# A change to a kernel

A Trainium2 kernel in Tile for eight cores. Each change is traced through the code before it is run; then its result is given, and at the end why.

## The inputs

From the reference program:

~~~python
D_MODEL = 1024
BATCH = 1
SEQ = 1024
DEPTH = 1
N_MIXERS = 2
N_HGRN = (DEPTH + N_MIXERS - 1) // N_MIXERS
N_CONV = DEPTH // N_MIXERS
HGRN_EXPAND = 128
HGRN_HEADS = D_MODEL // HGRN_EXPAND
HGRN_DK = HGRN_EXPAND
HGRN_FDIM = HGRN_HEADS * HGRN_DK
HGRN_DV = D_MODEL // HGRN_HEADS
HGRN_CHUNK = 64
CONV_WIDTH = 31
FFN_CONV_WIDTH = 3
D_FF = 2816
N_MOD = 6
EPS = 1e-6
kernel_name = "hybrid_hgrn2_conformer_convffn_adaln"
_drawn_inputs = setup_float32
def setup_float32(seed: int = 0) -> dict:
    key = jax.random.key(0)
    ks = jax.random.split(key, 24)
    D, F = D_MODEL, D_FF
    nrm = lambda k, shape, s: jax.random.normal(k, shape, jnp.float32) * s
    return {
        "x": nrm(ks[0], (BATCH, SEQ, D), 1.0),
        "c": nrm(ks[1], (BATCH, D), 1.0),
        "ada_w": nrm(ks[2], (DEPTH, D, N_MOD * D), 0.5 * D ** -0.5),
        "ada_b": nrm(ks[3], (DEPTH, N_MOD * D), 0.02),
        "pre_mix_g": 1.0 + nrm(ks[4], (DEPTH, D), 0.02),
        "post_mix_g": 1.0 + nrm(ks[5], (DEPTH, D), 0.02),
        "pre_ffn_g": 1.0 + nrm(ks[6], (DEPTH, D), 0.02),
        "post_ffn_g": 1.0 + nrm(ks[7], (DEPTH, D), 0.02),
        "hgrn_w_in": nrm(ks[8], (N_HGRN, D, 2 * HGRN_FDIM + 2 * D), D ** -0.5),
        "hgrn_lb_logits": nrm(ks[9], (DEPTH + 1, HGRN_FDIM), 1.0),
        "hgrn_gnorm_g": 1.0 + nrm(ks[10], (N_HGRN, HGRN_DV), 0.02),
        "hgrn_w_out": nrm(ks[11], (N_HGRN, D, D), D ** -0.5),
        "conv_w_in": nrm(ks[12], (N_CONV, D, 2 * D), D ** -0.5),
        "conv_b_in": nrm(ks[13], (N_CONV, 2 * D), 0.02),
        "conv_dw_w": nrm(ks[14], (N_CONV, CONV_WIDTH, D), CONV_WIDTH ** -0.5),
        "conv_dw_b": nrm(ks[15], (N_CONV, D), 0.02),
        "conv_ln_g": 1.0 + nrm(ks[16], (N_CONV, D), 0.02),
        "conv_ln_b": nrm(ks[17], (N_CONV, D), 0.02),
        "conv_w_out": nrm(ks[18], (N_CONV, D, D), D ** -0.5),
        "conv_b_out": nrm(ks[19], (N_CONV, D), 0.02),
        "ffn_w_up": nrm(ks[20], (DEPTH, D, 2 * F), D ** -0.5),
        "ffn_dw_w": nrm(ks[21], (DEPTH, FFN_CONV_WIDTH, 2 * F), FFN_CONV_WIDTH ** -0.5),
        "ffn_dw_b": nrm(ks[22], (DEPTH, 2 * F), 0.02),
        "ffn_w_down": nrm(ks[23], (DEPTH, F, D), F ** -0.5),
    }
def setup_float32(seed=0):
    import zlib
    import numpy as np
    out = dict(_drawn_inputs(seed))
    spreads = {}
    factors = {'pre_mix_g': 7.453,
     'post_mix_g': 8.0,
     'pre_ffn_g': 20.739,
     'post_ffn_g': 34.09,
     'hgrn_gnorm_g': 8.0,
     'ffn_dw_b': 21.505}
    for name, (base, spread) in spreads.items():
        noise = np.random.default_rng([zlib.crc32(name.encode()), seed]).standard_normal(out[name].shape)
        drawn = base * np.exp(spread * noise) if base else spread * noise
        out[name] = __import__('jax').numpy.asarray(drawn.astype(out[name].dtype))
    for name, factor in factors.items():
        out[name] = (out[name] * factor).astype(out[name].dtype)
    return out
def setup_inputs():
    return {k: jnp.asarray(v).astype(jnp.bfloat16) for k, v in setup_float32(0).items()}
~~~

## The kernel

This version passes the check below.

~~~python
from concourse import mybir
import concourse.bass as bass
dt = mybir.dt
BF, F32 = dt.bfloat16, dt.float32
ACT = mybir.ActivationFunctionType
ALU = mybir.AluOpType
EPS = 1e-6
GROUP = [list(range(8))]
def input_shard_spec():
    return {}
def bc(ap, axis, n):
    ap = ap.unsqueeze(axis)
    shape = list(ap.shape)
    shape[axis] = n
    return ap.to_broadcast(shape)
def kernel(tc, ins, outs):
    nc = tc.nc
    v, s, g, t, sp = nc.vector, nc.scalar, nc.gpsimd, nc.tensor, nc.sync
    x = ins["x"][0]
    ada = ins["ada_w"][0]
    w_in = ins["hgrn_w_in"][0]
    wu_d = ins["ffn_w_up"][0]
    wd_d = ins["ffn_w_down"][0]
    out = outs[0][0]
    act = s.activation
    pid = sp.partition_id()
    pid_v = v.partition_id()
    P = tc.sbuf_pool(name="P", bufs=1)
    p = P.__enter__()
    PS = tc.psum_pool(name="PS", bufs=1)
    ps = PS.__enter__()
    M = tc.sbuf_pool(name="M", bufs=1)
    m = M.__enter__()
    def pst(shape, dty, name, tag):
        return ps.tile(shape, dty, name=name, tag=tag, bufs={"pj": 3, "kv": 2}.get(tag, 1))
    def dep(inst, prev, cls):
        tc.add_manual_dep(inst.ins, prev.ins.name, mybir.DependencyInfo(cls, mybir.DependencyReason.DATA), reason="order")
        return inst
    def after(inst, prev):
        return dep(inst, prev, mybir.DependencyClass.NoSync)
    dma_chain = []
    def wload(dst, src, gate=None, depth=2):
        d = sp.dma_start(out=dst, in_=src)
        if gate is not None:
            dep(d, gate, mybir.DependencyClass.Sync)
        elif len(dma_chain) >= depth:
            dep(d, dma_chain[-depth], mybir.DependencyClass.Sync)
        dma_chain.append(d)
    NLE = "natural_log_exp_and_others"
    tab0 = s.preload_act_table_set(NLE)
    xr = m.tile([128, 1024], BF, name="xr")
    xh = m.tile([32, 1024], BF, name="xh")
    xn = m.tile([128, 1024], BF, name="xn")
    xnT = [m.tile([128, 4, 128], BF, name=f"xnT{i}") for i in range(2)]
    for h in range(2):
        sp.dma_start(out=xr[h * 64 : (h + 1) * 64, :], in_=x[bass.ds(pid * 64 + h * 512, 64), :])
    crow = p.tile([1, 128], BF, name="crow")
    sp.dma_start(out=crow[:], in_=ins["c"][0][bass.ds(pid * 128, 128)].unsqueeze(0))
    adaA = m.tile([128, 2048], BF, name="adaA")
    sp.dma_start(out=adaA[:], in_=ada[bass.ds(pid * 128, 128), 0:2048])
    adaB = m.tile([128, 4096], BF, name="adaB")
    w4 = [m.tile([128, 8, 128], BF, name=f"w4_{n}") for n in range(4)]
    def w4src(n):
        return w_in[:, bass.ds(pid * 128 + n * 1024, 128)].rearrange("(k p) c -> p k c", p=128)
    rowA = p.tile([112, 128], BF, name="rowA")
    rowB = p.tile([88, 128], BF, name="rowB")
    rowC = p.tile([59, 128], BF, name="rowC")
    dww = ins["ffn_dw_w"][0]
    def rows(dst, lo, src, eng):
        n = src.shape[0] // 128
        eng.dma_start(out=dst[lo : lo + n, :], in_=src.rearrange("(k p) -> k p", p=128))
    sp.dma_start(out=rowC[57:59, :], in_=ins["hgrn_lb_logits"][:, bass.ds(pid * 128, 128)])
    sp.dma_start(out=w4[1][:], in_=w4src(1))
    sp.dma_start(out=w4[0][:], in_=w4src(0))
    ident = p.tile([128, 128], BF, name="ident")
    v.memset(ident[:], 1.0)
    g.affine_select(out=ident[:], in_=ident[:], pattern=[[-1, 128]], compare_op=ALU.is_equal, fill=0.0, base=0, channel_multiplier=1)
    rows(rowC, 0, ins["ada_b"][0], g)
    rows(rowC, 48, ins["pre_mix_g"][0], g)
    rows(rowC, 56, ins["hgrn_gnorm_g"][0], g)
    g.dma_start(out=xh[:], in_=x.rearrange("(b t) d -> b t d", t=64)[:, 62:64, :])
    rows(rowA, 0, ins["post_mix_g"][0], g)
    rows(rowA, 8, ins["pre_ffn_g"][0], g)
    rows(rowA, 16, ins["post_ffn_g"][0], g)
    rows(rowA, 24, ins["ffn_dw_b"][0], g)
    rows(rowA, 68, dww[2], g)
    rows(rowB, 0, dww[0], g)
    rows(rowB, 44, dww[1], g)
    hT = [m.tile([128, 8, 4, 2, 64], BF, name=f"hT{i}") for i in range(2)]
    def tl(name, dty=BF, shape=(128, 512)):
        return m.tile(list(shape), dty, name=name, bufs=2)
    th = [tl("th", F32) for _ in range(2)]
    lf = [tl("lf", F32) for _ in range(2)]
    epst = p.tile([128, 1], F32, name="epst")
    v.memset(epst[:], EPS)
    one1 = p.tile([1, 1], BF, name="one1")
    v.memset(one1[:], 1.0)
    ones = p.tile([128, 128], BF, name="ones")
    v.memset(ones[:], 1.0)
    hmask = p.tile([128, 16], BF, name="hmask")
    v.memset(hmask[:], 1.0)
    v.memset(hmask[:, 0:2], 0.0)
    MS = tc.manual_schedule(engines={mybir.EngineType.PE})
    MS.__enter__()
    cps = pst([128, 1], F32, "cps", "tp")
    t.matmul(cps[:], crow[:], one1[:], start=True, stop=True)
    cT = p.tile([128, 2], F32, name="cT")
    v.tensor_copy(cT[:, 0:1], cps[:])
    v.tensor_scalar(cT[:, 1:2], cps[:], -80.0, None, ALU.max)
    ce = p.tile([128, 1], F32, name="ce")
    after(act(ce[:], cT[:, 1:2], ACT.Exp, scale=-1.0), tab0)
    v.tensor_scalar(ce[:], ce[:], 1.0, None, ALU.add)
    v.reciprocal(ce[:], ce[:])
    cond = p.tile([128, 1], BF, name="cond")
    v.tensor_mul(cond[:], cT[:, 0:1], ce[:])
    def matvec(adat, nj, name, tag="tp", prev=None):
        mp = pst([128, nj], F32, name + "ps", tag)
        for j in range(nj):
            a = t.matmul(mp[:, j : j + 1], adat[:, j * 128 : (j + 1) * 128], cond[:], start=True, stop=True)
            if prev is not None and j == 0:
                after(a, prev)
        mine = p.tile([128, nj], F32, name=name)
        v.tensor_copy(mine[:], mp[:])
        return mine, p.tile([128, 8, nj], F32, name=name + "e")
    m1, m1e = matvec(adaA, 16, "mod1")
    ssx = m.tile([128, 3], F32, name="ssx")
    jx = xn
    after(act(jx[:, 0:512], xr[:, 0:512], ACT.Square, accum_out=ssx[:, 0:1]), tab0)
    v.scalar_tensor_tensor(jx[:, 512:1024], xr[:, 512:1024], 1.0, xr[:, 512:1024], ALU.mult, ALU.mult, accum_out=ssx[:, 1:2])
    v.tensor_add(ssx[:, 2:3], ssx[:, 0:1], ssx[:, 1:2])
    act(ssx[:, 2:3], ssx[:, 2:3], ACT.Ln, bias=epst[:], scale=1.0 / 1024)
    act(ssx[:, 2:3], ssx[:, 2:3], ACT.Exp, scale=-0.5)
    v.tensor_scalar(xn[:], xr[:], ssx[:, 2:3], None, ALU.mult)
    xnp = pst([128, 8, 128], BF, "xnp", "pj")
    for k in range(8):
        lastT = t.transpose(xnp[:, k, :], xn[:, k * 128 : (k + 1) * 128], ident[:])
    v.tensor_copy(xnT[0][:], xnp[:, 0:4, :])
    s.copy(xnT[1][:], xnp[:, 4:8, :])
    def modsum(every, nj, off, name):
        mod = p.tile([128, nj], F32, name=name + "s")
        v.tensor_reduce(mod[:], every[:].rearrange("p r j -> p j r"), mybir.AxisListType.X, ALU.add)
        v.tensor_add(mod[:], mod[:], pC[:, off : off + nj])
        return mod
    def bcast(cc, dst, srct, sem):
        return cc.remote_dma_broadcast_einops(dst, srct, remote_sem=sem, repeat="R p f -> S p R f")
    hTf = [hT[i][:].rearrange("p r k h t -> p r (k h t)") for i in range(2)]
    with tc.collective(replica_groups=GROUP, shared_outs=[m1e[:], hT[0][:], hT[1][:]], sems=3, stream="ag") as cc:
        n0 = bcast(cc, m1e[:], m1[:], cc.sems[0])
        n1 = bcast(cc, hTf[0], xnT[0][:].rearrange("p k t -> p (k t)"), cc.sems[1])
        n2 = bcast(cc, hTf[1], xnT[1][:].rearrange("p k t -> p (k t)"), cc.sems[2])
        cc.wait_inc(cc.sems[0], n0, acquire=[m1e[:]])
        cc.wait_inc(cc.sems[1], n1, acquire=[hT[0][:]])
        cc.wait_inc(cc.sems[2], n2, acquire=[hT[1][:]])
    pC = p.tile([128, 59], F32, name="pC")
    tpc = pst([128, 59], BF, "tpc", "tp")
    t.transpose(tpc[:], rowC[:], ident[0:59, 0:59])
    v.tensor_copy(pC[:], tpc[:])
    xT = [p.tile([128, 8, 66], BF, name=f"xT{h}") for h in range(2)]
    xp = pst([128, 8, 128], BF, "xp", "op")
    for k in range(8):
        (t.transpose(xp[:, k, :], xr[:, k * 128 : (k + 1) * 128], ident[:]))
    for h in range(2):
        s.copy(xT[h][:, :, 2:66], xp[:, :, h * 64 : (h + 1) * 64])
    def warmup(n):
        warm = pst([128, 512], F32, "warm", "op")
        for i in range(n):
            t.matmul(warm[:], ones[:], xr[:, 0:512], start=True, stop=True)
    warmup(4)
    mod1 = modsum(m1e, 16, 0, "mod1")
    G1 = p.tile([128, 8], F32, name="G1")
    v.scalar_tensor_tensor(G1[:], mod1[:, 8:16], 1.0, pC[:, 48:56], ALU.add, ALU.mult)
    sh1 = p.tile([128, 8], BF, name="sh1")
    v.tensor_copy(sh1[:], mod1[:, 0:8])
    pbias = [p.tile([128, 1], F32, name=f"pbias{n}") for n in range(4)]
    def prep(n):
        br = pst([128, 1], F32, "br", "tp" if n % 2 else "ao")
        for k in range(8):
            t.matmul(br[:], w4[n][:, k, :], sh1[:, k : k + 1], start=(k == 0), stop=(k == 7))
        if n == 1:
            v.tensor_scalar(pbias[n][:], br[:], 0.5, None, ALU.mult)
        else:
            v.tensor_copy(pbias[n][:], br[:])
        if n >= 3:
            return g.tensor_mul(w4[n][:], w4[n][:], bc(G1[:], 2, 128))
        for k in range(8):
            last = v.tensor_scalar(w4[n][:, k, :], w4[n][:, k, :], G1[:, k : k + 1], None, ALU.mult)
        return last
    gate = prep(1)
    gate0 = prep(0)
    wload(w4[2][:], w4src(2), gate=gate)
    wload(w4[3][:], w4src(3))
    wload(adaB[:], ada[bass.ds(pid * 128, 128), 2048:6144])
    wo = p.tile([128, 8, 1024], BF, name="wo", tag="wo")
    for k in range(0, 8, 2):
        wload(wo[:, k : k + 2, :], ins["hgrn_w_out"][0, k * 128 : (k + 2) * 128, :].rearrange("(k p) c -> p k c", p=128))
    wu0 = p.tile([128, 8, 2, 1408], BF, name="wu0")
    CG = [(0, 256), (256, 512), (512, 768), (768, 1024), (1024, 1408)]
    def load_wu(w, base):
        for lo, hi in CG:
            for ab in range(2):
                c0_ = ab * 2816 + base
                wload(w[:, :, ab, lo:hi], wu_d[:, c0_ + lo : c0_ + hi].rearrange("(k p) c -> p k c", p=128))
    wu0_pieces = [(ab, lo, hi) for lo, hi in CG for ab in range(2)]
    def wu0_load(n0, n1, gate=None):
        for i, (ab, lo, hi) in enumerate(wu0_pieces[n0:n1]):
            wload(
                wu0[:, :, ab, lo:hi],
                wu_d[:, ab * 2816 + lo : ab * 2816 + hi].rearrange("(k p) c -> p k c", p=128),
                gate=gate if i == 0 else None,
            )
    wu0_load(0, 5)
    amask = m.tile([128, 128], BF, name="amask")
    smask = m.tile([128, 512], BF, name="smask")
    atm = [m.tile([128, 4, 128], BF, name=f"atm{h}") for h in range(2)]
    kis = [[m.tile([128, 8, 64], BF, name=f"ki{h}_{i}") for i in range(1, 4)] for h in range(2)]
    send = [m.tile([128, 8, 66], BF, name=f"send{h}") for h in range(2)]
    identf = p.tile([128, 128], F32, name="identf")
    g.memset(amask[:], 1.0)
    g.affine_select(out=amask[:], in_=amask[:], pattern=[[1, 128]], compare_op=ALU.is_ge, fill=0.0, base=0, channel_multiplier=-1)
    g.affine_select(out=amask[:, 64:128], in_=amask[:, 64:128], pattern=[[0, 64]], compare_op=ALU.is_ge, fill=0.0, base=-64, channel_multiplier=1)
    g.memset(smask[:], 1.0)
    g.memset(smask[:].rearrange("p (c l) -> p c l", l=64)[:, :, 0:1], 0.0)
    for h in range(2):
        g.memset(atm[h][:], 0.0)
        for i in range(2):
            g.memset(kis[h][i][:], 0.0)
    g.memset(send[0][:, 0, 0:2], 0.0)
    g.tensor_copy(identf[:], ident[:])
    lb = p.tile([128, 4], F32, name="lb")
    after(v.tensor_sub(lb[:, 0:1], pC[:, 58:59], pC[:, 57:58]), gate)
    v.tensor_scalar(lb[:, 0:1], lb[:, 0:1], 80.0, None, ALU.min)
    lastexp = act(lb[:, 0:1], lb[:, 0:1], ACT.Exp)
    v.tensor_scalar(lb[:, 0:1], lb[:, 0:1], 1.0, None, ALU.add)
    v.reciprocal(lb[:, 0:1], lb[:, 0:1])
    v.tensor_scalar(lb[:, 0:1], lb[:, 0:1], 4.54e-5, None, ALU.max)
    v.tensor_scalar(lb[:, 1:2], lb[:, 0:1], -0.5, 0.5, ALU.mult, ALU.add)
    v.tensor_scalar(lb[:, 2:3], lb[:, 0:1], 0.5, 0.5, ALU.mult, ALU.add)
    v.tensor_scalar(lb[:, 3:4], lb[:, 1:2], -1.0, None, ALU.mult)
    c1, c0, c1n = lb[:, 1:2], lb[:, 2:3], lb[:, 3:4]
    gn = p.tile([128, 1], F32, name="gn")
    v.tensor_copy(gn[:], pC[:, 56:57])
    vt = m.tile([128, 8, 128], BF, name="vt")
    S32 = []
    S16 = [m.tile([128, 4, 128], BF, name=f"S16_{i}", bufs=1) for i in range(4)]
    def proj_k(pp, n, h, k0):
        for k in range(k0, k0 + 4):
            t.matmul(pp[:], w4[n][:, k, :], hT[k // 4][:, :, k % 4, h, :], start=(k == 0), stop=(k == 7))
    def proj(n, h):
        pp = pst([128, 512], F32, "pj", "pj")
        proj_k(pp, n, h, 0)
        proj_k(pp, n, h, 4)
        return pp
    def vproj(h):
        pv = proj(2, h)
        vT = tl("qe")
        s.copy(vT[:], pv[:])
        return vT
    def vtrans(h, vT):
        vp = pst([128, 4, 128], BF, "vp", "tp")
        for b in range(4):
            t.transpose(vp[:, b, :], vT[:, b * 128 : (b + 1) * 128], ident[:])
        v.tensor_copy(vt[:, 4 * h : 4 * h + 4, :], vp[:])
    pf = [pst([128, 512], F32, "pj", "pj") for h in range(2)]
    warmup(3)
    for h in range(2):
        proj_k(pf[h], 1, h, 0)
    xhp = pst([128, 8, 32], BF, "xhp", "op")
    for k in range(8):
        (t.transpose(xhp[:, k, :], xh[:, k * 128 : (k + 1) * 128], ident[0:32, 0:32]))
    xhs = p.tile([128, 8, 34], BF, name="xhs")
    v.memset(xhs[:, :, 0:2], 0.0)
    (v.tensor_copy(xhs[:, :, 2:34], xhp[:]))
    for h in range(2):
        (v.tensor_copy(xT[h][:, :, 0:2], xhs[:, :, bass.ds(pid_v * 2 + 16 * h, 2)]))
    hm = p.tile([128, 2], BF, name="hm")
    v.tensor_copy(hm[:], hmask[:, bass.ds(pid_v * 2, 2)])
    pA = p.tile([128, 112], F32, name="pA")
    pB = p.tile([128, 88], F32, name="pB")
    for src, dst, n in ((rowA, pA, 112), (rowB, pB, 88)):
        tp = pst([128, 112], BF, "rps", "kv")
        (t.transpose(tp[:, 0:n], src[:], ident[0:n, 0:n]))
        (v.tensor_copy(dst[:], tp[:, 0:n]))
    warmup(1)
    for h in range(2):
        proj_k(pf[h], 1, h, 4)
    T = {}
    offs = {1: 0, 2: 2, 3: 5}
    oR = [p.tile([128, 8, 66], BF, name=f"oR{h}") for h in range(2)]
    S32 = []
    def tanh(key, src):
        T[key] = tl("th" if key[0] == "f" else "thq", F32)
        return act(T[key][:], src[:], ACT.Tanh, scale=0.5, bias=pbias[1][:])
    def lnf(h):
        T["lf", h] = tl("lf", F32)
        act(T["lf", h][:], T["f", h][:], ACT.Ln, scale=c1, bias=c0)
    def kk(h):
        T["kk", h] = tl("kk")
        v.tensor_scalar(T["kk", h][:], T["f", h][:], c1n, c1, ALU.mult, ALU.add)
    def scan(h):
        T["b", h] = tl("bcum", F32)
        v.tensor_tensor_scan(T["b", h][:], smask[:], T["lf", h][:], 0.0, ALU.mult, ALU.add)
    def esub(h):
        b16 = T["b", h][:].rearrange("p (c l) -> p c l", l=16)
        T["e", h] = tl("lf", F32)
        v.tensor_sub(T["e", h][:].rearrange("p (c l) -> p c l", l=16), b16, bc(b16[:, :, 7], 2, 16))
    def xfac(h):
        b4 = T["b", h][:].rearrange("p (c j l) -> p c j l", j=4, l=16)
        r = b4[:, :, :, 7]
        X = tl("X", F32, (128, 8, 18))
        for i in (1, 2, 3):
            v.tensor_sub(X[:, :, offs[i] : offs[i] + i + 1], bc(r[:, :, i], 2, i + 1), r[:, :, 0 : i + 1])
        v.tensor_copy(X[:, :, 9:13], r)
        v.tensor_sub(X[:, :, 13:17], bc(b4[:, :, 3, 15], 2, 4), r)
        v.tensor_copy(X[:, :, 17], b4[:, :, 3, 15])
        T["X", h] = X
    def exps(h):
        T["ke", h], T["E", h], T["qe", h] = tl("ke"), tl("E", F32, (128, 8, 18)), tl("qe")
        act(T["ke", h][:], T["e", h][:], ACT.Exp, scale=-1.0)
        act(T["E", h][:], T["X", h][:], ACT.Exp)
        act(T["qe", h][:], T["e", h][:], ACT.Exp)
    def silu(src, name, h):
        T[name, h] = tl(name)
        act(T[name, h][:], src[:], ACT.Silu, bias=pbias[0 if name == "qs" else 3][:])
    def v4(ap):
        return ap.rearrange("p (c j l) -> p c j l", j=4, l=16)
    def ktm(h):
        T["kt", h] = tl("kt")
        v.tensor_mul(T["kt", h][:], T["kk", h][:], T["ke", h][:])
    def kendm(h):
        T["kend", h] = tl("kend")
        v.tensor_mul(v4(T["kend", h][:]), v4(T["kt", h][:]), bc(T["E", h][:, :, 13:17], 3, 16))
    def qtm(h):
        T["qt", h] = tl("qt")
        v.tensor_mul(T["qt", h][:], T["qs", h][:], T["qe", h][:])
    def qim(h):
        T["qi", h] = tl("qi")
        g.tensor_mul(v4(T["qi", h][:]), v4(T["qt", h][:]), bc(T["E", h][:, :, 9:13], 3, 16))
    def kim(h, i, eng):
        eng.tensor_mul(
            kis[h][i - 1][:].rearrange("p c (j l) -> p c j l", l=16)[:, :, 0 : i + 1, :],
            v4(T["kt", h][:])[:, :, 0 : i + 1, :],
            bc(T["E", h][:, :, offs[i] : offs[i] + i + 1], 3, 16),
        )
    def vcopy(h, pv):
        T["vT", h] = tl("qe")
        act(T["vT", h][:], pv[:], ACT.Identity, bias=pbias[2][:])
    def vtr(h):
        vp = pst([128, 4, 128], BF, "vp", "tp")
        for b in range(4):
            t.transpose(vp[:, b, :], T["vT", h][:, b * 128 : (b + 1) * 128], ident[:])
        v.tensor_copy(vt[:, 4 * h : 4 * h + 4, :], vp[:])
    def kptr(h):
        kp = pst([128, 4, 128], BF, "kp", "tp")
        for b in range(4):
            t.transpose(kp[:, b, :], T["kend", h][:, b * 128 : (b + 1) * 128], ident[:])
        T["keT", h] = tl("keT", BF, (128, 4, 128))
        s.copy(T["keT", h][:], kp[:])
    def kvmm(h):
        T["kv", h] = []
        for half in range(2):
            kv = pst([128, 4, 128], F32, "kv", "kv")
            rows_ = slice(half * 64, half * 64 + 64)
            for b in range(4):
                t.matmul(kv[:, b, :], T["keT", h][rows_, b, :], vt[rows_, 4 * h + b, :], start=True, stop=True)
            T["kv", h].append(kv)
    def chain(h, q4):
        gi = 2 * h + q4
        S32.append(tl("S32", F32, (128, 4, 128)))
        for c in range(4):
            cc_ = 4 * q4 + c
            kvc = T["kv", h][cc_ % 2][:, cc_ // 2, :]
            cur = S32[gi][:, c, :]
            if gi == 0 and c == 0:
                v.tensor_copy(cur, kvc)
            else:
                prev = S32[gi][:, c - 1, :] if c else S32[gi - 1][:, 3, :]
                v.scalar_tensor_tensor(cur, prev, T["E", h][:, cc_, 17:18], kvc, ALU.mult, ALU.add)
    def s16(h, q4):
        s.copy(S16[2 * h + q4][:], S32[2 * h + q4][:])
    def atmm(h):
        at = pst([128, 4, 2, 4, 16], F32, "at", "ao")
        qt5 = T["qt", h][:].rearrange("p (m c j l) -> p m c j l", c=2, j=4, l=16)
        for i in (0, 3, 2, 1):
            for b in range(4):
                lhs = T["kt", h][:, b * 128 : (b + 1) * 128] if i == 0 else kis[h][i - 1][:, 2 * b : 2 * b + 2, :].rearrange("p c l -> p (c l)")
                t.matmul(at[:, b, :, i, :], lhs, qt5[:, b, :, i, :], start=True, stop=True)
        T["at", h] = at
    def atcopy(h):
        v.copy_predicated(
            atm[h][:],
            bc(amask[:].bitcast(dt.uint16), 1, 4),
            T["at", h][:].rearrange("p m c j l -> p m (c j l)"),
        )
    def opmm(h):
        op = pst([128, 512], F32, "op", "op")
        T["op", h] = op
        for b in range(4):
            for half in range(2):
                c = 8 * h + 2 * b + half
                o_ = op[:, b * 128 + half * 64 : b * 128 + half * 64 + 64]
                t.matmul(o_, vt[:, 4 * h + b, :], atm[h][:, b, half * 64 : half * 64 + 64], start=True, stop=(c == 0))
                if c:
                    t.matmul(o_, S16[(c - 1) // 4][:, (c - 1) % 4, :], T["qi", h][:, (2 * b + half) * 64 : (2 * b + half) * 64 + 64], start=False, stop=True)
        T["osq", h] = tl("osq")
        act(T["osq", h][:], op[:], ACT.Square)
    def ogm(h):
        T["og", h] = tl("og", F32)
        v.scalar_tensor_tensor(T["og", h][:], T["op", h][:], gn[:], T["gs", h][:], ALU.mult, ALU.mult)
    def ssomm(h):
        T["sso", h] = pst([128, 512], F32, "sso", "ao")
        t.matmul(T["sso", h][:], ones[:], T["osq", h][:], start=True, stop=True)
    def rsom(h):
        rso = tl("th", F32)
        T["rso", h] = rso
        act(rso[:], T["sso", h][:], ACT.Ln, bias=epst[:], scale=1.0 / 128)
        act(rso[:], rso[:], ACT.Exp, scale=-0.5)
    def sendm(h):
        v.tensor_mul(
            send[h][:, :, 2:66],
            T["og", h][:].rearrange("p (b l) -> p b l", l=64),
            T["rso", h][:].rearrange("p (b l) -> p b l", l=64),
        )
        T["sent", h] = v.tensor_copy(send[h][:, 1:8, 0:2], send[h][:, 0:7, 64:66])
        if h == 1:
            v.tensor_copy(send[1][:, 0, 0:2], send[0][:, 7, 64:66])
    def projh(n, h, part, pp=None):
        if part == 0:
            pp = pst([128, 512], F32, "pj", "pj")
        proj_k(pp, n, h, 4 * part)
        return pp
    def tab():
        s.preload_act_table_set(NLE)
    x1j = p.tile([128, 8, 2, 64], BF, name="x1j")
    h2 = [p.tile([128, 8, 66], BF, name=f"h2_{h}") for h in range(2)]
    lexp = []
    def pt(name):
        return p.tile([128, 8, 66], BF, name=name, bufs=2)
    def colnorm(sq, name):
        sp_ = pst([128, 66], F32, name + "p", "tp")
        for k in range(8):
            t.matmul(sp_[:], ones[:], sq[:, k, :], start=(k == 0), stop=(k == 7))
        rs = p.tile([128, 66], F32, name=name, bufs=2)
        act(rs[:], sp_[:], ACT.Ln, bias=epst[:], scale=1.0 / 1024)
        rsb = p.tile([128, 66], BF, name=name + "b", bufs=2)
        a = act(rsb[:], rs[:], ACT.Exp, scale=-0.5)
        lexp.append(a)
        return rsb
    lastyp = [None]
    def ymm(h):
        ysq, u = pt("ysq"), pt("u")
        for q in range(2):
            yp = pst([128, 4, 66], F32, "yp", "pj")
            for i in range(4):
                mm = 4 * q + i
                for hh in range(8):
                    lastyp[0] = t.matmul(yp[:, i, :], wo[:, hh, mm * 128 : (mm + 1) * 128], oR[h][:, hh, :], start=(hh == 0), stop=(hh == 7))
            act(ysq[:, 4 * q : 4 * q + 4, :], yp[:], ACT.Square)
            v.tensor_mul(u[:, 4 * q : 4 * q + 4, :], yp[:], bc(A1[:, 4 * q : 4 * q + 4], 2, 66))
        return ysq, u
    def post_a(h, ysq, u):
        rs1 = colnorm(ysq, "rs1")
        x1, xsq = pt("x1"), pt("xsq")
        v.tensor_mul(u[:], u[:], bc(rs1[:], 1, 8))
        v.tensor_add(x1[:], u[:], xT[h][:])
        act(xsq[:, 0:4, :], x1[:, 0:4, :], ACT.Square)
        v.tensor_mul(xsq[:, 4:8, :], x1[:, 4:8, :], x1[:, 4:8, :])
        xa = pt("ysq")
        g.tensor_mul(xa[:], x1[:], bc(A2[:], 2, 66))
        return x1, xa, xsq
    def post_b(h, x1, xa, xsq):
        z = pt("u")
        rs2 = colnorm(xsq, "rs2")
        v.tensor_mul(z[:], xa[:], bc(rs2[:], 1, 8))
        v.tensor_add(h2[h][:, 0:5, :], z[:, 0:5, :], bc(sh2[:, 0:5], 2, 66))
        g.tensor_add(h2[h][:, 5:8, :], z[:, 5:8, :], bc(sh2[:, 5:8], 2, 66))
        if h == 0:
            v.tensor_mul(h2[0][:, :, 0:2], h2[0][:, :, 0:2], bc(hm[:], 1, 8))
        g.tensor_copy(x1j[:, :, h, :], x1[:, :, 2:66])
    MS2 = tc.manual_schedule(engines={mybir.EngineType.DVE, mybir.EngineType.Activation})
    MS2.__enter__()
    tanh(("f", 0), pf[0])
    kk(0)
    tanh(("f", 1), pf[1])
    tab()
    lnf(0)
    lnf(1)
    prep(2)
    prep(3)
    kk(1)
    q0 = proj(0, 0)
    scan(0)
    esub(0)
    xfac(0)
    exps(0)
    v0 = proj(2, 0)
    vcopy(0, v0)
    ktm(0)
    kendm(0)
    s.preload_act_table_set("silu_and_others")
    silu(q0, "qs", 0)
    g0 = projh(3, 0, 0)
    vtr(0)
    kptr(0)
    projh(3, 0, 1, g0)
    kim(0, 3, v)
    kim(0, 2, v)
    kim(0, 1, g)
    qtm(0)
    qim(0)
    kvmm(0)
    silu(g0, "gs", 0)
    chain(0, 0)
    s16(0, 0)
    atmm(0)
    chain(0, 1)
    s16(0, 1)
    atcopy(0)
    q1 = proj(0, 1)
    silu(q1, "qs", 1)
    m2, m2e = matvec(adaB, 32, "mod2", "tp")
    g1 = projh(3, 1, 0)
    opmm(0)
    projh(3, 1, 1, g1)
    ssomm(0)
    silu(g1, "gs", 1)
    tab()
    rsom(0)
    scan(1)
    esub(1)
    ogm(0)
    xfac(1)
    sendm(0)
    with tc.collective(replica_groups=GROUP, shared_outs=[m2e[:], oR[0][:]], sems=2, stream="a2a0") as cc:
        n0 = bcast(cc, m2e[:], m2[:], cc.sems[0])
        n1 = cc.remote_dma_broadcast_einops(oR[0][:], send[0][:], remote_sem=cc.sems[1], rearrange="R p S f -> S p R f")
        cc.wait_inc(cc.sems[0], n0, acquire=[m2e[:]])
        cc.wait_inc(cc.sems[1], n1, acquire=[oR[0][:]])
    wu0_load(5, 9, T["sent", 0])
    v1 = proj(2, 1)
    exps(1)
    vcopy(1, v1)
    ktm(1)
    kendm(1)
    qtm(1)
    warmup(4)
    vtr(1)
    warmup(2)
    kptr(1)
    kim(1, 3, v)
    kim(1, 2, v)
    kim(1, 1, v)
    qim(1)
    warmup(2)
    kvmm(1)
    chain(1, 0)
    s16(1, 0)
    atmm(1)
    chain(1, 1)
    s16(1, 1)
    atcopy(1)
    mod2 = modsum(m2e, 32, 16, "mod2")
    A1 = p.tile([128, 8], F32, name="A1")
    v.tensor_mul(A1[:], mod2[:, 0:8], pA[:, 0:8])
    A2 = p.tile([128, 8], F32, name="A2")
    v.scalar_tensor_tensor(A2[:], mod2[:, 16:24], 1.0, pA[:, 8:16], ALU.add, ALU.mult)
    sh2 = mod2[:, 8:16]
    A3 = p.tile([128, 8], F32, name="A3")
    v.tensor_mul(A3[:], mod2[:, 24:32], pA[:, 16:24])
    yu0 = ymm(0)
    opmm(1)
    ogm(1)
    ssomm(1)
    rsom(1)
    sendm(1)
    with tc.collective(replica_groups=GROUP, shared_outs=[oR[1][:]], sems=1, stream="a2a1") as cc:
        n1 = cc.remote_dma_broadcast_einops(oR[1][:], send[1][:], remote_sem=cc.sems[0], rearrange="R p S f -> S p R f")
        cc.wait_inc(cc.sems[0], n1, acquire=[oR[1][:]])
    MS2.__exit__(None, None, None)
    NS = 10
    gt = p.tile([128, 22, 2, 64], BF, name="gt")
    nup = [0]
    lsilu = [None]
    lastup = [None]
    def ffn_up(wu, ii, i, hs, defer=None):
        tag = "op" if nup[0] % 4 == 3 else "pj"
        nup[0] += 1
        nh = len(hs)
        up = pst([128, 2, nh, 66], F32, "up", tag)
        for ab in range(2):
            for j, h in enumerate(hs):
                for k in range(8):
                    lastup[0] = t.matmul(up[:, ab, j, :], wu[:, k, ab, ii * 128 : (ii + 1) * 128], h2[h][:, k, :], start=(k == 0), stop=(k == 7))
        cv = p.tile([128, 2, nh, 64], F32, name=f"cv{nh}", bufs=10 if nh == 1 else 3)
        for ab in range(2):
            ch = i + 22 * ab
            act(cv[:, ab], up[:, ab, :, 2:66], ACT.Identity, scale=pA[:, 68 + ch : 69 + ch], bias=pA[:, 24 + ch : 25 + ch])
            v.scalar_tensor_tensor(cv[:, ab], up[:, ab, :, 1:65], pB[:, 44 + ch : 45 + ch], cv[:, ab], ALU.mult, ALU.add)
            v.scalar_tensor_tensor(cv[:, ab], up[:, ab, :, 0:64], pB[:, ch : ch + 1], cv[:, ab], ALU.mult, ALU.add)
        def gatem():
            sa = p.tile([128, nh, 64], F32, name=f"sa{nh}", bufs=4)
            a = act(sa[:], cv[:, 0], ACT.Silu)
            for le in lexp:
                after(a, le)
            lsilu[0] = a
            g.tensor_mul(gt[:, i, hs[0] : hs[0] + nh, :], sa[:], cv[:, 1])
        if defer is None:
            gatem()
        else:
            defer.append(gatem)
    post_b(0, *post_a(0, *yu0))
    M.__exit__(None, None, None)
    wu0_load(9, 10, T["sent", 1])
    L = tc.sbuf_pool(name="L", bufs=1, reuse_waits="tile")
    l = L.__enter__()
    wu1 = l.tile([128, 8, 2, 1408], BF, name="wu1")
    load_wu(wu1, 1408)
    wd = l.tile([128, 22, 1024], BF, name="wd")
    for k in range(0, 22, 2):
        wload(wd[:, k : k + 2, :], wd_d[k * 128 : (k + 2) * 128, :].rearrange("(k p) c -> p k c", p=128))
    def up_any(i, hs, defer=None):
        ffn_up(*((wu0, i) if i < 11 else (wu1, i - 11)), i, hs, defer)
    Brow = l.tile([128, 1024], F32, name="Brow")
    def brow(hh):
        bp = pst([128, 4, 128], F32, "bp", "ao")
        for q in range(4):
            t.matmul(bp[:, q, :], bc(A3[:, hh * 4 + q], 1, 128), identf[:], start=True, stop=True)
        s.copy(Brow[:, hh * 512 : (hh + 1) * 512], bp[:].rearrange("p q c -> p (q c)"))
    every = p.tile([128, 4, 8, 256], BF, name="every", tag="wo")
    ss3 = l.tile([128, 2], F32, name="ss3")
    yb = l.tile([128, 2, 512], F32, name="yb")
    y2s = [pst([128, 512], F32, "y2", "kv") for n in range(2)]
    def down(f, n):
        t.matmul(y2s[n][:], gt[:, f].rearrange("p h t -> p (h t)"), wd[:, f, n * 512 : (n + 1) * 512], start=(f == 0), stop=(f == 21))
    yu1 = ymm(1)
    later = []
    up_any(0, [0], later)
    up_any(1, [0], later)
    pa1 = post_a(1, *yu1)
    for i in range(2, 6):
        up_any(i, [0], later)
    post_b(1, *pa1)
    tab3 = after(s.preload_act_table_set("silu_and_others"), lexp[-1])
    lexp.append(tab3)
    for f in later:
        f()
    brow(0)
    for i in range(6, NS):
        up_any(i, [0])
    brow(1)
    x1t = l.tile([128, 8, 128], BF, name="x1t")
    xtp = pst([128, 8, 128], BF, "xtp", "ao")
    nd = 0
    for i in range(12):
        if i < NS:
            up_any(i, [1])
        up_any(NS + i, [0, 1])
        if i == 2:
            for q in range(8):
                t.transpose(xtp[:, q, :], x1j[:, q].rearrange("p h t -> p (h t)"), ident[:])
            v.tensor_copy(x1t[:], xtp[:])
        if i >= 5:
            for f in range(nd, nd + 2):
                for n in range(2):
                    down(f, n)
            nd += 2
    tab4 = after(s.preload_act_table_set(NLE), lsilu[0])
    for n in range(2):
        for f in range(nd, 22):
            down(f, n)
    MS.__exit__(None, None, None)
    for n in range(2):
        y2 = y2s[n]
        jk = l.tile([128, 512], BF, name="jk", bufs=1)
        act(jk[:], y2[:], ACT.Square, accum_out=ss3[:, n : n + 1])
        v.tensor_mul(yb[:, n, :], y2[:], Brow[:, n * 512 : (n + 1) * 512])
    v.tensor_add(ss3[:, 0:1], ss3[:, 0:1], ss3[:, 1:2])
    after(act(ss3[:, 0:1], ss3[:, 0:1], ACT.Ln, bias=epst[:], scale=1.0 / 1024), tab4)
    act(ss3[:, 0:1], ss3[:, 0:1], ACT.Exp, scale=-0.5)
    fin = l.tile([128, 4, 256], BF, name="fin")
    x1f = x1t[:].rearrange("p k c -> p (k c)")
    ybf = yb[:].rearrange("p k c -> p (k c)")
    with tc.collective(replica_groups=GROUP, shared_outs=[every[:]], sems=4, stream="fin") as cc:
        incs = []
        for n in range(4):
            c = slice(n * 256, (n + 1) * 256)
            v.scalar_tensor_tensor(fin[:, n, :], ybf[:, c], ss3[:, 0:1], x1f[:, c], ALU.mult, ALU.add)
            incs.append(bcast(cc, every[:, n], fin[:, n, :], cc.sems[n]))
        for n in range(4):
            cc.wait_inc(cc.sems[n], incs[n], acquire=[every[:, n]])
    for n in range(4):
        for h in range(2):
            (sp if h == 0 else s).dma_start(
                out=out[h * 512 : (h + 1) * 512, n * 256 : (n + 1) * 256].rearrange("(r t) f -> t r f", t=64),
                in_=every[h * 64 : (h + 1) * 64, n],
            )
    L.__exit__(None, None, None)
    PS.__exit__(None, None, None)
    P.__exit__(None, None, None)
~~~

## The check

Each version is built for the chip and then run in the instruction-level simulator with its race detector on. The run must end, and the outputs must be finite and agree with the reference within bounds. A version can fail by a data race, a semaphore race, a deadlock, NaN or inf, wrong values, a read of memory that it has not written, or a refusal by the build. The simulator fills memory that was never written with NaN and refuses most reads of bytes that still belong to an earlier tile. Tile gives a tile its slot at its first write; tiles of one tag take their slots in the order in which the code first writes them, while other ready work may be reordered; a deadlock over slots is found when the kernel is built. The race detector takes semaphore waits and drains, with what follows from them, as order. Queue order serves between TensorE's matmuls and transposes, except in the row-tile case below; on another engine it does not order a compute instruction's write after an earlier compute instruction's read, whatever the distance. It also counts as data races, when nothing orders them, two engines on one PSUM bank and 32-partition quadrant, reads included; two matmuls from different row tiles of one tiling mode into one bank and quadrant; and two Pool instructions in which different Q7 cores both read or both write the same 16 partitions, the cores being counted from each operand's start partition. A wait on an engine's compute instruction covers its earlier compute instructions. Most reads of SBUF or PSUM bytes last written under another tensor's name are refused, padding included.

## Change 1, to the kernel above

~~~diff
--- before.py
+++ after.py
@@ -161,8 +161,8 @@
         (t.transpose(xp[:, k, :], xr[:, k * 128 : (k + 1) * 128], ident[:]))
     for h in range(2):
         s.copy(xT[h][:, :, 2:66], xp[:, :, h * 64 : (h + 1) * 64])
-    def warmup(n):
-        warm = pst([128, 512], F32, "warm", "op")
+    def warmup(n, tag="op"):
+        warm = pst([128, 512], F32, "warm", tag)
         for i in range(n):
             t.matmul(warm[:], ones[:], xr[:, 0:512], start=True, stop=True)
     warmup(4)
@@ -214,7 +214,8 @@
     atm = [m.tile([128, 4, 128], BF, name=f"atm{h}") for h in range(2)]
     kis = [[m.tile([128, 8, 64], BF, name=f"ki{h}_{i}") for i in range(1, 4)] for h in range(2)]
     send = [m.tile([128, 8, 66], BF, name=f"send{h}") for h in range(2)]
-    identf = p.tile([128, 128], F32, name="identf")
+    sel = p.tile([16, 8, 128], BF, name="sel")
+    Brow = p.tile([128, 1024], F32, name="Brow")
     g.memset(amask[:], 1.0)
     g.affine_select(out=amask[:], in_=amask[:], pattern=[[1, 128]], compare_op=ALU.is_ge, fill=0.0, base=0, channel_multiplier=-1)
     g.affine_select(out=amask[:, 64:128], in_=amask[:, 64:128], pattern=[[0, 64]], compare_op=ALU.is_ge, fill=0.0, base=-64, channel_multiplier=1)
@@ -225,7 +226,9 @@
         for i in range(2):
             g.memset(kis[h][i][:], 0.0)
     g.memset(send[0][:, 0, 0:2], 0.0)
-    g.tensor_copy(identf[:], ident[:])
+    g.memset(sel[:], 1.0)
+    g.affine_select(out=sel[:], in_=sel[:], pattern=[[-2, 8], [0, 128]], compare_op=ALU.is_ge, fill=0.0, base=0, channel_multiplier=1)
+    g.affine_select(out=sel[:], in_=sel[:], pattern=[[2, 8], [0, 128]], compare_op=ALU.is_ge, fill=0.0, base=1, channel_multiplier=-1)
     lb = p.tile([128, 4], F32, name="lb")
     after(v.tensor_sub(lb[:, 0:1], pC[:, 58:59], pC[:, 57:58]), gate)
     v.tensor_scalar(lb[:, 0:1], lb[:, 0:1], 80.0, None, ALU.min)
@@ -297,7 +300,7 @@
         T["kk", h] = tl("kk")
         v.tensor_scalar(T["kk", h][:], T["f", h][:], c1n, c1, ALU.mult, ALU.add)
     def scan(h):
-        T["b", h] = tl("bcum", F32)
+        T["b", h] = m.tile([128, 512], F32, name="bcum", bufs=3)
         v.tensor_tensor_scan(T["b", h][:], smask[:], T["lf", h][:], 0.0, ALU.mult, ALU.add)
     def esub(h):
         b16 = T["b", h][:].rearrange("p (c l) -> p c l", l=16)
@@ -365,7 +368,7 @@
             T["kv", h].append(kv)
     def chain(h, q4):
         gi = 2 * h + q4
-        S32.append(tl("S32", F32, (128, 4, 128)))
+        S32.append(m.tile([128, 4, 128], F32, name="bcum", bufs=3))
         for c in range(4):
             cc_ = 4 * q4 + c
             kvc = T["kv", h][cc_ % 2][:, cc_ // 2, :]
@@ -404,7 +407,7 @@
         T["osq", h] = tl("osq")
         act(T["osq", h][:], op[:], ACT.Square)
     def ogm(h):
-        T["og", h] = tl("og", F32)
+        T["og", h] = tl("th", F32)
         v.scalar_tensor_tensor(T["og", h][:], T["op", h][:], gn[:], T["gs", h][:], ALU.mult, ALU.mult)
     def ssomm(h):
         T["sso", h] = pst([128, 512], F32, "sso", "ao")
@@ -445,20 +448,21 @@
         a = act(rsb[:], rs[:], ACT.Exp, scale=-0.5)
         lexp.append(a)
         return rsb
-    lastyp = [None]
-    def ymm(h):
-        ysq, u = pt("ysq"), pt("u")
+    def ymm_pe(h):
+        yps = []
         for q in range(2):
             yp = pst([128, 4, 66], F32, "yp", "pj")
             for i in range(4):
                 mm = 4 * q + i
                 for hh in range(8):
-                    lastyp[0] = t.matmul(yp[:, i, :], wo[:, hh, mm * 128 : (mm + 1) * 128], oR[h][:, hh, :], start=(hh == 0), stop=(hh == 7))
-            act(ysq[:, 4 * q : 4 * q + 4, :], yp[:], ACT.Square)
-            v.tensor_mul(u[:, 4 * q : 4 * q + 4, :], yp[:], bc(A1[:, 4 * q : 4 * q + 4], 2, 66))
-        return ysq, u
-    def post_a(h, ysq, u):
-        rs1 = colnorm(ysq, "rs1")
+                    t.matmul(yp[:, i, :], wo[:, hh, mm * 128 : (mm + 1) * 128], oR[h][:, hh, :], start=(hh == 0), stop=(hh == 7))
+            yps.append(yp)
+        return pt("ysq"), pt("u"), yps
+    def ysqm(ysq, yps, q):
+        act(ysq[:, 4 * q : 4 * q + 4, :], yps[q][:], ACT.Square)
+    def um(u, yps, q):
+        v.tensor_mul(u[:, 4 * q : 4 * q + 4, :], yps[q][:], bc(A1[:, 4 * q : 4 * q + 4], 2, 66))
+    def post_a(h, rs1, u):
         x1, xsq = pt("x1"), pt("xsq")
         v.tensor_mul(u[:], u[:], bc(rs1[:], 1, 8))
         v.tensor_add(x1[:], u[:], xT[h][:])
@@ -476,6 +480,17 @@
         if h == 0:
             v.tensor_mul(h2[0][:, :, 0:2], h2[0][:, :, 0:2], bc(hm[:], 1, 8))
         g.tensor_copy(x1j[:, :, h, :], x1[:, :, 2:66])
+    def brow():
+        hp = pst([16, 128], BF, "hp", "tp")
+        t.transpose(hp[:], hl[:].rearrange("p k s -> p (k s)"), ident[:])
+        hlT = p.tile([16, 128], BF, name="hlT")
+        s.copy(hlT[:], hp[:])
+        return hlT
+    def brow2(hlT, hh):
+        bp = pst([128, 4, 128], F32, "bp", "ao")
+        for q in range(4):
+            t.matmul(bp[:, q, :], sel[:, hh * 4 + q, :], hlT[:], start=True, stop=True)
+        s.copy(Brow[:, hh * 512 : (hh + 1) * 512], bp[:].rearrange("p q c -> p (q c)"))
     MS2 = tc.manual_schedule(engines={mybir.EngineType.DVE, mybir.EngineType.Activation})
     MS2.__enter__()
     tanh(("f", 0), pf[0])
@@ -518,6 +533,9 @@
     q1 = proj(0, 1)
     silu(q1, "qs", 1)
     m2, m2e = matvec(adaB, 32, "mod2", "tp")
+    with tc.collective(replica_groups=GROUP, shared_outs=[m2e[:]], sems=1, stream="mod2") as cc:
+        n0 = bcast(cc, m2e[:], m2[:], cc.sems[0])
+        cc.wait_inc(cc.sems[0], n0, acquire=[m2e[:]])
     g1 = projh(3, 1, 0)
     opmm(0)
     projh(3, 1, 1, g1)
@@ -529,35 +547,6 @@
     esub(1)
     ogm(0)
     xfac(1)
-    sendm(0)
-    with tc.collective(replica_groups=GROUP, shared_outs=[m2e[:], oR[0][:]], sems=2, stream="a2a0") as cc:
-        n0 = bcast(cc, m2e[:], m2[:], cc.sems[0])
-        n1 = cc.remote_dma_broadcast_einops(oR[0][:], send[0][:], remote_sem=cc.sems[1], rearrange="R p S f -> S p R f")
-        cc.wait_inc(cc.sems[0], n0, acquire=[m2e[:]])
-        cc.wait_inc(cc.sems[1], n1, acquire=[oR[0][:]])
-    wu0_load(5, 9, T["sent", 0])
-    v1 = proj(2, 1)
-    exps(1)
-    vcopy(1, v1)
-    ktm(1)
-    kendm(1)
-    qtm(1)
-    warmup(4)
-    vtr(1)
-    warmup(2)
-    kptr(1)
-    kim(1, 3, v)
-    kim(1, 2, v)
-    kim(1, 1, v)
-    qim(1)
-    warmup(2)
-    kvmm(1)
-    chain(1, 0)
-    s16(1, 0)
-    atmm(1)
-    chain(1, 1)
-    s16(1, 1)
-    atcopy(1)
     mod2 = modsum(m2e, 32, 16, "mod2")
     A1 = p.tile([128, 8], F32, name="A1")
     v.tensor_mul(A1[:], mod2[:, 0:8], pA[:, 0:8])
@@ -566,12 +555,54 @@
     sh2 = mod2[:, 8:16]
     A3 = p.tile([128, 8], F32, name="A3")
     v.tensor_mul(A3[:], mod2[:, 24:32], pA[:, 16:24])
-    yu0 = ymm(0)
+    hl = p.tile([128, 8, 2], BF, name="hl")
+    v.tensor_copy(hl[:, :, 0], A3[:])
+    v.tensor_sub(hl[:, :, 1], A3[:], hl[:, :, 0])
+    sendm(0)
+    with tc.collective(replica_groups=GROUP, shared_outs=[oR[0][:]], sems=1, stream="a2a0") as cc:
+        n1 = cc.remote_dma_broadcast_einops(oR[0][:], send[0][:], remote_sem=cc.sems[0], rearrange="R p S f -> S p R f")
+        cc.wait_inc(cc.sems[0], n1, acquire=[oR[0][:]])
+    wu0_load(5, 10, T["sent", 0])
+    v1 = proj(2, 1)
+    exps(1)
+    vcopy(1, v1)
+    ktm(1)
+    kendm(1)
+    qtm(1)
+    warmup(2)
+    hlT = brow()
+    vtr(1)
+    brow2(hlT, 0)
+    kptr(1)
+    kim(1, 3, v)
+    kim(1, 2, v)
+    kim(1, 1, v)
+    qim(1)
+    brow2(hlT, 1)
+    kvmm(1)
+    chain(1, 0)
+    s16(1, 0)
+    atmm(1)
+    ysq0, u0, yps0 = ymm_pe(0)
+    ysqm(ysq0, yps0, 0)
+    ysqm(ysq0, yps0, 1)
+    chain(1, 1)
+    s16(1, 1)
+    um(u0, yps0, 0)
+    um(u0, yps0, 1)
+    rs1_0 = colnorm(ysq0, "rs1")
+    atcopy(1)
+    warmup(2)
     opmm(1)
+    pa0 = post_a(0, rs1_0, u0)
+    warmup(2, "kv")
+    ssomm(1)
+    warmup(1, "kv")
+    post_b(0, *pa0)
     ogm(1)
-    ssomm(1)
     rsom(1)
     sendm(1)
+    warmup(2, "kv")
     with tc.collective(replica_groups=GROUP, shared_outs=[oR[1][:]], sems=1, stream="a2a1") as cc:
         n1 = cc.remote_dma_broadcast_einops(oR[1][:], send[1][:], remote_sem=cc.sems[0], rearrange="R p S f -> S p R f")
         cc.wait_inc(cc.sems[0], n1, acquire=[oR[1][:]])
@@ -607,9 +638,7 @@
             gatem()
         else:
             defer.append(gatem)
-    post_b(0, *post_a(0, *yu0))
     M.__exit__(None, None, None)
-    wu0_load(9, 10, T["sent", 1])
     L = tc.sbuf_pool(name="L", bufs=1, reuse_waits="tile")
     l = L.__enter__()
     wu1 = l.tile([128, 8, 2, 1408], BF, name="wu1")
@@ -619,34 +648,31 @@
         wload(wd[:, k : k + 2, :], wd_d[k * 128 : (k + 2) * 128, :].rearrange("(k p) c -> p k c", p=128))
     def up_any(i, hs, defer=None):
         ffn_up(*((wu0, i) if i < 11 else (wu1, i - 11)), i, hs, defer)
-    Brow = l.tile([128, 1024], F32, name="Brow")
-    def brow(hh):
-        bp = pst([128, 4, 128], F32, "bp", "ao")
-        for q in range(4):
-            t.matmul(bp[:, q, :], bc(A3[:, hh * 4 + q], 1, 128), identf[:], start=True, stop=True)
-        s.copy(Brow[:, hh * 512 : (hh + 1) * 512], bp[:].rearrange("p q c -> p (q c)"))
     every = p.tile([128, 4, 8, 256], BF, name="every", tag="wo")
     ss3 = l.tile([128, 2], F32, name="ss3")
     yb = l.tile([128, 2, 512], F32, name="yb")
     y2s = [pst([128, 512], F32, "y2", "kv") for n in range(2)]
     def down(f, n):
         t.matmul(y2s[n][:], gt[:, f].rearrange("p h t -> p (h t)"), wd[:, f, n * 512 : (n + 1) * 512], start=(f == 0), stop=(f == 21))
-    yu1 = ymm(1)
     later = []
-    up_any(0, [0], later)
-    up_any(1, [0], later)
-    pa1 = post_a(1, *yu1)
-    for i in range(2, 6):
+    for i in range(4):
+        up_any(i, [0], later)
+    ysq1, u1, yps1 = ymm_pe(1)
+    for q in range(2):
+        ysqm(ysq1, yps1, q)
+        um(u1, yps1, q)
+    up_any(4, [0], later)
+    up_any(5, [0], later)
+    pa1 = post_a(1, colnorm(ysq1, "rs1"), u1)
+    for i in range(6, 8):
         up_any(i, [0], later)
     post_b(1, *pa1)
     tab3 = after(s.preload_act_table_set("silu_and_others"), lexp[-1])
     lexp.append(tab3)
     for f in later:
         f()
-    brow(0)
-    for i in range(6, NS):
+    for i in range(8, NS):
         up_any(i, [0])
-    brow(1)
     x1t = l.tile([128, 8, 128], BF, name="x1t")
     xtp = pst([128, 8, 128], BF, "xtp", "ao")
     nd = 0
~~~

### Trace

1. The hunks, in the diff's order.
 - `warmup` takes a tag, "op" or "kv".
 - `identf` goes; `sel` [16, 8, 128] BF and `Brow` [128, 1024] F32 join pool P. Pool fills `sel` with a memset and two selects.
 - `scan` and `chain` share tag "bcum", 3 slots.
 - `ogm` moves from tag "og" to "th", 2 slots.
 - `ymm` splits into `ymm_pe`, `ysqm` and `um`; `post_a` takes `rs1`.
 - `brow` transposes `hl` into "tp"; `brow2` multiplies `sel` by `hlT` into "ao".
 - `m2e` gets its own collective, stream "mod2", one semaphore; "a2a0" drops to one.
 - `modsum`, `A1`..`A3` and `hl` move before `sendm(0)`; `wu0_load(5, 10, ...)` absorbs the tenth piece.
 - Token half 0's output projection and post work interleave with head half 1.
 - The tail defers eight up tiles instead of six; the `brow` calls there go.

2. Are `sel`'s masks right? The first select keeps p - 2k >= 0, the second 1 + 2k - p >= 0, so p is 2k or 2k+1. For k=0 rows 0 and 1 survive, for k=3 rows 6 and 7, for k=7 rows 14 and 15. `hl` viewed "p k s -> p (k s)" has column 2k for the high part and 2k+1 for `A3` minus it. After the transpose, `bp[:, q, :]` at column n is high plus low of A3[n, k], identical on every partition. The former `bc(A3)` by `identf` product gave that too. The low part holds the bf16 remainder, so the rounding is far below bf16. Values agree.

3. Operand legality: `hp` is [16, 128] BF, written by a transpose of BF data, unit step, even run. The product has K=16 from partition 0 for both operands, output 2 KiB, one bank. Could a short-K matmul race with 128-row ones in "ao"? Before it `sso` is read by `rsom(0)`, and after it `at` must wait for the ACT copy into `Brow`, so each handover passes a reader on another engine with a semaphore. The four products share one row tile. Closed.

4. The "bcum" ring, first writes in DVE order: b0 slot 0, S32[0] slot 1, S32[1] slot 2, b1, S32[2], S32[3]. b1 takes slot 0: b0's readers `esub(0)` and `xfac(0)` precede. S32[2] takes S32[0]'s slot: its last readers are `chain(0, 1)` at c=0 and `s16(0, 0)`, both earlier; `chain(1, 0)` then reads S32[1][:, 3], still held. S32[3] takes b1's slot, read last by `xfac(1)`. All six have 2048 bytes and each is written whole. No cycle.

5. The "th" ring: f0, f1, rso0, og0, og1, rso1. rso0 follows `kk(0)` and `lnf(0)`; og0 needs f1 free, whose readers `lnf(1)` and `kk(1)` are earlier. `sendm(0)` reads rso0 and og0 before `ogm(1)` reuses the first and `rsom(1)` the second. The two tiles made at the top are never written and take no slot. Holds.

6. Does waiting early for `m2e` close a cycle between cores? `m2` needs `adaB`, `cond`, a "tp" bank freed by the `keT` copy, and a DVE copy that precedes `modsum`. No core needs a peer's later work to send it, so no core's broadcast stands behind its own DVE's wait. `A1`, `A2`, `sh2` and `hl` follow the `acquire`. The new collective has its own semaphore, so no other increment meets its wait.

7. PSUM slots on the new PE order.
 - "tp": m2, hp, vp, kp, rs1p, rs2p. vp waits for the ACT copy to `hlT`, which follows `exps(1)` and `vcopy(1)`.
 - "ao": sso0, bp, bp, at1, sso1. `atmm(1)` waits for the second `Brow` copy, itself ahead of `s16(1, 0)` on ACT.
 - "pj": q1, g1, v1 hold three; yp0 takes q1's and yp1 g1's, both read by Silu earlier.
 - "op": op0 is freed by `ogm(0)`, warm comes and goes, then op1 is held until `ogm(1)`; the warmups in that span use "kv".
 - "kv": the warm tiles need kv freed by `chain(1, 1)`, which DVE runs before `um` and `atcopy(1)`; PE has by then passed `opmm(1)`. y2 comes later.

8. Could the three manual orders lock? PE: atmm, projection, colnorm, opmm, ssomm, rs2. ACT: s16(1, 0), two Squares, s16(1, 1), rs1, osq, xsq, rs2, rso1. DVE: chain(1, 0), chain(1, 1), um, atcopy, post_a, z, ogm, sendm. `opmm(1)` waits for `atcopy(1)`, which follows `um`, which waits for yp and nothing later; `post_a` waits for rs1, ahead of osq on ACT; z waits for rs2, which waits for xsq. Every edge points forward. The projection waits for oR[0], sent from `sendm(0)` on all cores before this stretch.

9. ACT and DVE both read yp banks. Would that be a bank conflict? Both touch the same tile, and Tile serialises same-bank pairs of different engines within a tensor. The two yp tiles have separate banks. Closed.

10. The `pt` rings: ysq0, xa0, ysq1, xa1 and u0, z0, u1, z1; each third entry reuses a tile read in the finished first post stage. Deferred `cv1` tiles number 8 of 10, and i=8, 9 fill the rest after the gates are traced. `lexp` holds four Exps and `tab3`, so Silu follows them; Square, Ln, Exp and Identity before it need no Silu set.

11. Memory: P gains about 5.9 KiB, M loses 6 KiB ("og" two slots, "S32" and "bcum" four to three). P plus L grows under 2 KiB and sums to about 203,000 bytes of about 212,800. `xr`, `send` and the rest of M are last used before `M.__exit__`; `Brow`, `hl` and `sel` sit in P. The lost gate on `T["sent", 1]` only paced a load into `wu0`, which has no earlier user; wu1's reuse of M is covered by `reuse_waits="tile"`.

12. No fault survived. The riskiest access is the "bcum" reuse for S32[2], closed by `chain(0, 1)` and `s16(0, 0)` preceding it, with the op1 hold closed by `warmup(2, "kv")`. The expected outcome is a pass; the residual risk lies in the extra collective stream, which the Trainium skill does not describe.

Verdict before the run: it passes the check (chance of passing: 82 in 100).

### Result

The version passed the check.

## Why change 1 passed

A near version deadlocked:

~~~text
concourse.bass_interp.DeadlockException: Deadlock detected!
Tile every_970 (needed by I-2211, InstRemoteDMABroadcastHostgenTriggerAnt from kernel.py::708) is waiting for a slot of tag 'wo' of pool 'P' (bufs=1); all of that tag's slots are held by wo_291.
Tile warm_899 (needed by I-900, InstMatmult from kernel.py::167) is waiting for a slot of tag 'op' of pool 'PS' (bufs=1); all of that tag's slots are held by op_872.
If the tiles on a line above must be live at the same time, raise bufs= for their tag or give some of them another tag.
Core 0, ins I-901, InstMatmult from kernel.py::167 deadlocked waiting for instruction I-900, InstMatmult from kernel.py::167 to start in instruction I-901
[cut]
~~~

From that version to this one:

~~~diff
--- before.py
+++ after.py
@@ -162,6 +162,6 @@
     for h in range(2):
         s.copy(xT[h][:, :, 2:66], xp[:, :, h * 64 : (h + 1) * 64])
-    def warmup(n):
-        warm = pst([128, 512], F32, "warm", "op")
+    def warmup(n, tag="op"):
+        warm = pst([128, 512], F32, "warm", tag)
         for i in range(n):
             t.matmul(warm[:], ones[:], xr[:, 0:512], start=True, stop=True)
@@ -596,12 +596,12 @@
     opmm(1)
     pa0 = post_a(0, rs1_0, u0)
-    warmup(2)
+    warmup(2, "kv")
     ssomm(1)
-    warmup(1)
+    warmup(1, "kv")
     post_b(0, *pa0)
     ogm(1)
     rsom(1)
     sendm(1)
-    warmup(2)
+    warmup(2, "kv")
     with tc.collective(replica_groups=GROUP, shared_outs=[oR[1][:]], sems=1, stream="a2a1") as cc:
         n1 = cc.remote_dma_broadcast_einops(oR[1][:], send[1][:], remote_sem=cc.sems[0], rearrange="R p S f -> S p R f")
~~~

The place most likely to break is the "op" tag, which has one slot. `opmm(1)` fills it with op_872, and its last reader is `ogm(1)` on VectorE. After `opmm(1)` three warmups follow on the PE queue, two of them ahead of `ogm(1)` in the code, and PE, DVE and Activation are all in manual order, so nothing can be moved around a blocked instruction.

The near version wrote those warmups without a tag, so warm_899 needed the "op" slot. Its first matmul, I-900, waits for op_872 to be freed. Counting the printed tiles and instructions from op_872 puts I-900 in the `warmup(2)` straight after `post_a(0, rs1_0, u0)`.

`ogm(1)` comes after `post_b(0, *pa0)` on DVE. That needs `rs2`, whose column-norm matmuls follow this warmup on PE. So PE waits for DVE and DVE waits for PE. The blocked `every_970`, waiting on wo_291, is downstream: the later reads of `wo` sit on the stalled PE queue.

`warmup(2, "kv")` and `warmup(1, "kv")`, both ahead of the `rs2` matmuls on PE, break the cycle. The two "kv" slots were last read by `chain(1, 1)`, which DVE runs before `atcopy(1)`, and `opmm(1)` already waits for `atcopy(1)`. The rule comes from the message: a tile waits until its tag has a free slot.

On a chip. No chip run of this version is shown, and a pass in the simulator leaves that open.

The trace in hindsight. The forecast was right. Step 7 decided it: it says op1 is held until `ogm(1)`, that "the warmups in that span use "kv"", and that `chain(1, 1)` frees those slots earlier. Step 8 gives the three engine orders that the near version's cycle runs through.

Two figures are false, and neither changes the finding. Step 11: "P gains about 5.9 KiB"; `sel`, `Brow`, `hl` and `hlT` add 6,432 bytes less 512 for `identf`, 5,920 bytes or 5.8 KiB. The same step puts P plus L at "about 203,000 bytes"; the tiles in the code add up to about 208,000, still under about 212,800.

Step 4's "S32[3] takes b1's slot" rests on a guess, since S32[1]'s slot is free by then too; both are safe. The pass settles step 12's doubt about the extra "mod2" stream for this build and simulator.

To carry over. When filler matmuls are placed among interleaved stages under manual engine order, check that their PSUM tag is not held by a tile whose last reader, on another engine, waits for later work on the same PE queue.
